# A change to a kernel

A Trainium2 kernel in Tile. Each change is traced through the code before it is run; then its result is given, and at the end why.

## The inputs

From the reference program:

~~~python
D_MODEL = 1024
BATCH = 1
SEQ = 512
DEPTH = 2
SSM_HEAD_DIM = 64
SSM_HEADS = D_MODEL // SSM_HEAD_DIM
SSM_WIDTH = SSM_HEADS * SSM_HEAD_DIM
SSM_GROUPS = 2
SSM_STATE = 128
SSM_CONV = 7
SSM_CHUNK = 128
ATTN_HEAD_DIM = 64
ATTN_HEADS = D_MODEL // ATTN_HEAD_DIM
ATTN_KV_HEADS = ATTN_HEADS // 4
ATTN_WIDTH = ATTN_HEADS * ATTN_HEAD_DIM
KV_WIDTH = ATTN_KV_HEADS * ATTN_HEAD_DIM
WINDOW = 128
ATTN_BLOCK = 128
KEY_SPAN = ATTN_BLOCK + 2 * WINDOW
REL_BUCKETS = 32
REL_MAX_DIST = 128
MIX_WIDTH = SSM_WIDTH + ATTN_WIDTH
D_FF = 256 * ((8 * D_MODEL // 3 + 255) // 256)
FFN_CONV = 3
NORM_EPS = 1e-6
BC_WIDTH = SSM_GROUPS * SSM_STATE
CONV_CH = SSM_WIDTH + 2 * BC_WIDTH
Z_END = SSM_WIDTH
XBC_END = Z_END + CONV_CH
DT_END = XBC_END + 2 * SSM_HEADS
Q_END = DT_END + ATTN_WIDTH
K_END = Q_END + KV_WIDTH
IN_COLS = K_END + KV_WIDTH
kernel_name = "hymba_ssd_swa_convffn_encoder"
_drawn_inputs = setup_inputs
def setup_inputs(seed: int = 0) -> dict:
    key = jax.random.key(seed)
    ks = jax.random.split(key, 20)
    f32 = jnp.float32
    def nrm(k, shape, scale):
        return jax.random.normal(k, shape, f32) * scale
    dt0 = jnp.exp(jax.random.uniform(ks[6], (DEPTH, 2, SSM_HEADS), f32,
                                     math.log(1e-3), math.log(1e-1)))
    return {
        "x": nrm(ks[0], (BATCH, SEQ, D_MODEL), 1.0),
        "rel_bias": nrm(ks[1], (REL_BUCKETS, ATTN_HEADS), 0.5),
        "norm1_w": 1.0 + nrm(ks[2], (DEPTH, D_MODEL), 0.05),
        "w_in": nrm(ks[3], (DEPTH, D_MODEL, IN_COLS), D_MODEL ** -0.5),
        "conv_w": nrm(ks[4], (DEPTH, SSM_CONV, CONV_CH), SSM_CONV ** -0.5),
        "conv_b": nrm(ks[5], (DEPTH, CONV_CH), 0.01),
        "dt_bias": dt0 + jnp.log(-jnp.expm1(-dt0)),
        "a_log": jnp.log(jax.random.uniform(ks[7], (DEPTH, 2, SSM_HEADS), f32, 1.0, 16.0)),
        "d_skip": 1.0 + nrm(ks[8], (DEPTH, SSM_HEADS), 0.1),
        "ssm_norm_w": 1.0 + nrm(ks[9], (DEPTH, SSM_WIDTH), 0.05),
        "attn_sink": nrm(ks[10], (DEPTH, ATTN_HEADS), 0.5),
        "w_out": nrm(ks[11], (DEPTH, MIX_WIDTH, D_MODEL), MIX_WIDTH ** -0.5),
        "norm2_w": 1.0 + nrm(ks[12], (DEPTH, D_MODEL), 0.05),
        "w_up": nrm(ks[13], (DEPTH, D_MODEL, 2 * D_FF), D_MODEL ** -0.5),
        "ffn_conv_w": nrm(ks[14], (DEPTH, FFN_CONV, D_FF), FFN_CONV ** -0.5),
        "ffn_conv_b": nrm(ks[15], (DEPTH, D_FF), 0.01),
        "w_down": nrm(ks[16], (DEPTH, D_FF, D_MODEL), D_FF ** -0.5),
        "final_norm_w": 1.0 + nrm(ks[17], (D_MODEL,), 0.05),
    }
def setup_inputs(seed=0):
    import zlib
    import numpy as np
    out = dict(_drawn_inputs(seed))
    spreads = {}
    factors = {'conv_b': 3.829, 'attn_sink': 8.0, 'ffn_conv_b': 8.0}
    for name, (base, spread) in spreads.items():
        noise = np.random.default_rng([zlib.crc32(name.encode()), seed]).standard_normal(out[name].shape)
        drawn = base * np.exp(spread * noise) if base else spread * noise
        out[name] = __import__('jax').numpy.asarray(drawn.astype(out[name].dtype))
    for name, factor in factors.items():
        out[name] = (out[name] * factor).astype(out[name].dtype)
    return out
~~~

## The kernel

This version passes the check below.

~~~python
from contextlib import ExitStack
import concourse.bass as bass
import concourse.tile as tile
from concourse import mybir
from concourse._compat import with_exitstack
F32 = mybir.dt.float32
F32R = mybir.dt.float32r
AF = mybir.ActivationFunctionType
ALU = mybir.AluOpType
PSUM = bass.MemoryType.PSUM
DRAM = bass.MemoryType.DRAM
P = 128
L = 512
NT = L // P
D = 1024
KT = D // P
DEPTH = 2
GROUPS = 2
GH = 8
HD = 64
SSM_W = 1024
X0 = 1024
B0 = 2048
C0 = 2304
DT0 = 2560
Q0 = 2592
K0 = 3616
V0 = 3872
NKV = 4
FF = 2816
FT = FF // P
SPAN = 384
NEG = -1.0e30
EPS = 1e-6
LAG = 2
TAIL = 3
WBUF = 3
RBUF = 3
RATE_A = 1.2
RATE_S = 1.4
@with_exitstack
def encoder_kernel(
    ctx: ExitStack,
    tc: tile.TileContext,
    x_in: bass.AP,
    rel_bias: bass.AP,
    norm1_w: bass.AP,
    w_in: bass.AP,
    conv_w: bass.AP,
    conv_b: bass.AP,
    dt_bias: bass.AP,
    a_log: bass.AP,
    d_skip: bass.AP,
    ssm_norm_w: bass.AP,
    attn_sink: bass.AP,
    w_out: bass.AP,
    norm2_w: bass.AP,
    w_up: bass.AP,
    ffn_conv_w: bass.AP,
    ffn_conv_b: bass.AP,
    w_down: bass.AP,
    final_norm_w: bass.AP,
    onehot: bass.AP,
    out: bass.AP,
):
    nc = tc.nc
    mm, turn128 = nc.tensor.matmul, nc.tensor.transpose
    V, S, G = nc.vector, nc.scalar, nc.gpsimd
    def f(ap):
        return ap.bitcast(F32)
    def pool(name, **kw):
        return tc.tile_pool(name=name, **kw)
    cp = ctx.enter_context(pool("const", bufs=1))
    rawp = ctx.enter_context(pool("raw", bufs=RBUF))
    wp = ctx.enter_context(pool("wsplit", bufs=WBUF))
    tp = ctx.enter_context(pool("acts", bufs=9))
    xp = ctx.enter_context(pool("stream", bufs=4))
    smp = ctx.enter_context(pool("small", bufs=4))
    dp = ctx.enter_context(pool("dram", bufs=1, space=DRAM))
    psd = ctx.enter_context(pool("psd", bufs=4, space=PSUM))
    pss = ctx.enter_context(pool("pss", bufs=4, space=PSUM))
    uid = [0]
    def nm(s):
        uid[0] += 1
        return f"{s}_{uid[0]}"
    def dense_bank():
        return psd.tile([P, 512], F32, tag="d", name=nm("pd"))
    def small_bank():
        return pss.tile([P, 512], F32, tag="s", name=nm("psm"))
    units = []
    raws = {}
    splits = {}
    order = {}
    scaled = {}
    pos = {"raw": 0, "split": 0}
    def take(key):
        idx = order[key]
        with tc.high_priority():
            prep_split(idx + WBUF)
            prep_raw(idx + WBUF + RBUF - 1)
        return splits.pop(key)
    def kcols(w, kt0, nkt, c0, ncol):
        return w[kt0 * P : (kt0 + nkt) * P, c0 : c0 + ncol].rearrange("(k p) c -> p k c", p=P)
    def multi_unit(w, kt0, nkt, cols):
        tot = sum(c[1] for c in cols)
        pieces = []
        off = 0
        for c0, ncol in cols:
            pieces.append((kt0, nkt, c0, ncol, off, tot))
            off += ncol
        return pieces
    def prep_raw(n):
        while pos["raw"] < min(n, len(units)):
            key, (w, pieces) = units[pos["raw"]]
            raw = rawp.tile([P, 1024], F32, tag="raw", name=nm("raw"))
            for kt0, nkt, c0, ncol, off, pitch in pieces:
                dst = raw[:, : nkt * pitch].rearrange("p (k c) -> p k c", k=nkt)
                nc.sync.dma_start(dst[:, :, off : off + ncol], kcols(w, kt0, nkt, c0, ncol))
            raws[key] = raw
            pos["raw"] += 1
    def prep_split(n):
        while pos["split"] < min(n, len(units)):
            prep_raw(pos["split"] + 1)
            key, (w, pieces) = units[pos["split"]]
            used = pieces[0][1] * pieces[0][5]
            raw = raws.pop(key)
            hi = wp.tile([P, 1024], F32R, tag="whi", name=nm("whi"))
            lo = wp.tile([P, 1024], F32R, tag="wlo", name=nm("wlo"))
            if key in scaled:
                n = used // len(scaled[key])
                for k, col in enumerate(scaled[key]):
                    ks, wcol = slice(k * n, (k + 1) * n), nprm[:, col, key[0] : key[0] + 1]
                    S.activation(hi[:, ks], raw[:, ks], AF.Copy, scale=wcol)
                    V.scalar_tensor_tensor(lo[:, ks], raw[:, ks], wcol, f(hi[:, ks]), ALU.mult, ALU.subtract)
            else:
                S.copy(hi[:, :used], raw[:, :used])
                V.tensor_tensor(lo[:, :used], raw[:, :used], f(hi[:, :used]), ALU.subtract)
            splits[key] = (hi, lo)
            pos["split"] += 1
    def add_unit(key, w, kt0, nkt, cols):
        order[key] = len(units)
        units.append((key, (w, multi_unit(w, kt0, nkt, cols))))
    for i in range(DEPTH):
        wi, wo, wu, wd = w_in[i], w_out[i], w_up[i], w_down[i]
        for j, (k0, n) in enumerate(((0, 3), (3, 3), (6, 2))):
            add_unit((i, "vdt", j), wi, k0, n, [(V0, 256), (DT0, 32)])
        def pair(name, cols):
            for j in range(2):
                add_unit((i, name, j), wi, 4 * j, 4, cols)
        pair("k", [(K0, 256)])
        for nme in ("bc0", "q0", "xa0", "q1", "xb0", "q2", "bc1", "q3", "xa1", "xb1"):
            g = int(nme[-1])
            if nme[0] == "q":
                pair(nme, [(Q0 + 256 * g, 256)])
            elif nme[0] == "b":
                pair(nme, [(B0 + P * g, P), (C0 + P * g, P)])
            else:
                pair(nme, [(X0 + 512 * g + 256 * (nme[1] == "b"), 256)])
        for g in range(GROUPS):
            for half in range(2):
                pair(f"z{g}{half}", [(512 * g + 256 * half, 256)])
        for half in range(2):
            for j in range(6):
                kt0 = (8 + 2 * j) if j < 4 else 2 * (j - 4)
                add_unit((i, f"o{half}", j), wo, kt0, 2, [(512 * half, 512)])
                if j >= 4:
                    scaled[i, f"o{half}", j] = (kt0, kt0 + 1)
        for j in range(4):
            add_unit((i, "o2", j), wo, 4 + j, 1, [(0, 1024)])
            scaled[i, "o2", j] = (4 + j,)
        for p in range(FT // 2):
            for nme, c0 in (("g", 0), ("u", FF)):
                for j in range(2):
                    add_unit((i, f"{nme}{p}", j), wu, 4 * j, 4, [(c0 + 256 * p, 256)])
        for j in range(FT):
            add_unit((i, "dn", j), wd, j, 1, [(0, 1024)])
    def tri(name, op, base, cm, step, src):
        t = cp.tile([P, P], F32R, name=name)
        G.affine_select(out=t, in_=src, pattern=[[step, P]], compare_op=op, fill=0.0, base=base, channel_multiplier=cm)
        return t
    x_dram = dp.tile([L, D], F32, name="x_dram")
    def stream_tile():
        return xp.tile([P, D], F32, tag="x4", name=nm("x4"))
    def load_x(src):
        tiles = [stream_tile() for _ in range(NT)]
        for t in range(NT):
            nc.sync.dma_start(tiles[t], src[t * P : (t + 1) * P, :])
        return tiles
    def norm_weight(npool, src):
        wb = npool.tile([P, D], F32, tag="wb", name=nm("wb"), bufs=2)
        nc.sync.dma_start(wb, src.unsqueeze(0).broadcast_to([P, D]))
        return wb
    start = ExitStack()
    start.enter_context(tc.manual_schedule())
    first = ctx.enter_context(ExitStack())
    npool0 = first.enter_context(pool("norm1_0", bufs=1, reuse_waits="tile", side="right"))
    x_sb = [stream_tile() for _ in range(NT)]
    wrow = npool0.tile([1, D], F32, name="wrow")
    nc.scalar.dma_start(wrow, norm1_w[0:1])
    nc.sync.dma_start(x_sb[0], x_in[0:P])
    for t in range(1, NT):
        nc.sync.dma_start(x_sb[t], x_in[t * P : (t + 1) * P])
        prep_raw(t)
    ones = cp.tile([P, P], F32, name="ones")
    G.memset(ones, 1.0)
    warm = cp.tile([P, 1], F32, name="warm")
    S.activation(warm, ones[:, 0:1], AF.Exp)
    ident = cp.tile([P, P], F32, name="ident")
    G.affine_select(out=ident, in_=ones, pattern=[[-1, P]], compare_op=ALU.is_equal, fill=0.0, base=0, channel_multiplier=1)
    mhalf = cp.tile([P, 1], F32, name="mhalf")
    G.memset(mhalf, -0.5)
    wb0 = npool0.tile([P, D], F32, name="wb0")
    for b in range(2):
        psw = small_bank()
        mm(psw, ones[0:1], wrow[:, 512 * b : 512 * b + 512], start=True, stop=True)
        V.tensor_copy(wb0[:, 512 * b : 512 * b + 512], psw)
    def load_toep(g):
        src = table[4 * g : 4 * g + 4].unsqueeze(0).broadcast_to([P, 4, 512])
        nc.gpsimd.dma_start(toep[g].rearrange("h p c -> p h c"), src)
    def setup():
        for dst, row, n, r in ((cprm, crow, 12, DEPTH * 8), (fprm, frow, FT, DEPTH * 4), (nprm, nrow, KT, DEPTH)):
            ps = small_bank()
            pv = ps[:, : n * r].rearrange("p (a b) -> p a b", a=n)
            for j in range(n):
                turn128(pv[:, j, :], row[:, j * P : (j + 1) * P], ident[:r, :r])
            V.tensor_copy(dst, pv)
    def mm3(o, lh, ll, rh, rl, start, stop):
        mm(o, lh, rh, start=start, stop=False)
        mm(o, lh, rl, start=False, stop=False)
        mm(o, ll, rh, start=False, stop=stop)
    def act_tile(dt=F32R):
        return tp.tile([P, 4, L], dt, tag="t8", name=nm("t8"))
    def rstd_of(ss, n, width=1):
        ms = smp.tile([P, width], F32, tag=f"ms{width}", name=nm("ms"))
        G.tensor_scalar(ms, ss, 1.0 / n, EPS, ALU.mult, ALU.add)
        rs = smp.tile([P, width], F32, tag=f"rs{width}", name=nm("rs"))
        G.tensor_tensor(rs, ms, mhalf.broadcast_to([P, width]), ALU.pow)
        return rs
    first_xn = {}
    def first_square(t):
        xn = npool0.tile([P, D], F32, tag="xn", name=nm("xn"), bufs=3)
        ss = smp.tile([P, 1], F32, tag="ss1", name=nm("ss"))
        S.activation(xn, x_sb[t], AF.Square, scale=1.0 / 32.0, accum_out=ss)
        rs = smp.tile([P, 1], F32, tag="rs1", name=nm("rs"))
        G.tensor_scalar(rs, ss, EPS, None, ALU.add)
        G.tensor_tensor(rs, rs, mhalf, ALU.pow)
        first_xn[t] = xn, rs
    def first_scale(t):
        xn, rs = first_xn[t]
        for b in range(2):
            cs = slice(512 * b, 512 * b + 512)
            V.scalar_tensor_tensor(xn[:, cs], x_sb[t][:, cs], rs, wb0[:, cs], ALU.mult, ALU.mult)
    def first_turn(t):
        for b in range(2):
            turn_split(first_xn[t][0], t, b, hT)
    def turn_split(xn, t, b, dst):
        ps = small_bank()
        pv = ps.rearrange("p (k c) -> p k c", k=4)
        for j in range(4):
            kt = 4 * b + j
            turn128(pv[:, j, :], xn[:, kt * P : (kt + 1) * P], ident)
        h, l = dst[b]
        hs, ls = h[:, :, t * P : (t + 1) * P], l[:, :, t * P : (t + 1) * P]
        S.copy(hs, pv)
        V.tensor_tensor(ls, pv, f(hs), ALU.subtract)
    def norm_token(npool, t, wb, dst):
        xn = npool.tile([P, D], F32, tag="xn", name=nm("xn"), bufs=4)
        ss = smp.tile([P, 2], F32, tag="ss", name=nm("ss"))
        halves = [slice(512 * b, 512 * b + 512) for b in range(2)]
        for b, cs in enumerate(halves):
            sq = xn[:, cs]
            if dst is None and b == 0:
                G.tensor_tensor(sq, x_sb[t][:, cs], wb[:, cs], ALU.mult)
                sq = npool.tile([P, 512], F32, tag="sq", name=nm("sq"), bufs=2)
            S.activation(sq, x_sb[t][:, cs], AF.Square, scale=1.0 / 32.0, accum_out=ss[:, b : b + 1])
        rs = smp.tile([P, 1], F32, tag="rs1", name=nm("rs"))
        G.tensor_scalar(rs, ss[:, 0:1], ss[:, 1:2], EPS, ALU.add, ALU.add)
        G.tensor_tensor(rs, rs, mhalf, ALU.pow)
        for b, cs in enumerate(halves):
            if dst is None:
                if b == 0:
                    S.mul(xn[:, cs], xn[:, cs], rs)
                else:
                    V.scalar_tensor_tensor(xn[:, cs], x_sb[t][:, cs], rs, wb[:, cs], ALU.mult, ALU.mult)
                nc.sync.dma_start(out[t * P : (t + 1) * P, cs], xn[:, cs])
            elif b == 0:
                V.scalar_tensor_tensor(xn[:, cs], x_sb[t][:, cs], rs, wb[:, cs], ALU.mult, ALU.mult)
            else:
                S.mul(xn[:, cs], x_sb[t][:, cs], rs)
                G.tensor_tensor(xn[:, cs], xn[:, cs], wb[:, cs], ALU.mult)
        if dst is None:
            return
        for b in range(2):
            turn_split(xn, t, b, dst)
    def ws_part(key, j, acts, banks, w=None, sl=slice(0, L)):
        hi, lo = w or take(key + (j,))
        hv = hi.rearrange("p (k c) -> p k c", k=4)
        lv = lo.rearrange("p (k c) -> p k c", k=4)
        ah, al = acts[j]
        for c in range(2):
            cs = slice(c * P, (c + 1) * P)
            for k in range(4):
                mm3(
                    banks[c][:, sl],
                    hv[:, k, cs],
                    lv[:, k, cs],
                    ah[:, k, sl],
                    al[:, k, sl],
                    start=(j == 0 and k == 0),
                    stop=(j == 1 and k == 3),
                )
    def ws_pair(key, acts, parts=1):
        banks = [dense_bank() for _ in range(2)]
        if parts == 1:
            for j in range(2):
                ws_part(key, j, acts, banks)
        else:
            ws = [take(key + (j,)) for j in range(2)]
            n = L // parts
            for p in range(parts):
                for j in range(2):
                    ws_part(key, j, acts, banks, ws[j], slice(p * n, (p + 1) * n))
        return banks
    def bc_last(ap, n):
        return ap.unsqueeze(2).broadcast_to([P, ap.shape[1], n])
    def conv(dst, src, taps, bias, nt):
        half = nt // 2
        S.activation(dst, src, AF.Identity, bias=bias, scale=taps[half])
        for k in range(nt):
            d = k - half
            if d == 0:
                continue
            lo, hi = max(0, -d), min(L, L - d)
            V.scalar_tensor_tensor(dst[:, lo:hi], src[:, lo + d : hi + d], taps[k], dst[:, lo:hi], ALU.mult, ALU.add)
    class Side:
        def __init__(self):
            self.steps = []
            self.credit = 0.0
        def run(self, gen, rate):
            for _ in gen:
                self.credit = min(self.credit + rate, 2.0)
                while self.credit >= 1.0 and self.steps:
                    self.credit -= 1.0
                    self.steps.pop(0)()
        def finish(self):
            while self.steps:
                self.steps.pop(0)()
    hT = [(act_tile(), act_tile()) for _ in range(2)]
    t_le = tri("t_le", ALU.is_ge, 0, -1, 1, ones)
    t_ge = tri("t_ge", ALU.is_ge, 0, 1, -1, ones)
    t_gt = tri("t_gt", ALU.is_gt, 0, 1, -1, ones)
    t_lt = tri("t_lt", ALU.is_gt, 0, -1, 1, ones)
    behind = t_gt.bitcast(mybir.dt.int32)
    def bcast(name, src, width):
        t = cp.tile([P, width], F32, name=name)
        nc.sync.dma_start(t, src.unsqueeze(0).broadcast_to([P, width]))
        return t
    dtb_all = bcast("dtb_all", dt_bias.rearrange("a b c -> (a b c)"), DEPTH * 32)
    alog_all = bcast("alog_all", a_log.rearrange("a b c -> (a b c)"), DEPTH * 32)
    skip_all = bcast("skip_all", d_skip.rearrange("a b -> (a b)"), DEPTH * 16)
    sink_all = bcast("sink_all", attn_sink.rearrange("a b -> (a b)"), DEPTH * 16)
    expa_all = cp.tile([P, DEPTH * 32], F32, name="expa_all")
    cprm = cp.tile([P, 12, DEPTH * 8], F32, name="cprm")
    fprm = cp.tile([P, FT, DEPTH * 4], F32, name="fprm")
    nprm = cp.tile([P, KT, DEPTH], F32, name="nprm")
    table = dp.tile([16, 512], F32, name="table")
    sums = [dp.tile([NT, 32, P], F32, name=f"sums{i}") for i in range(DEPTH)]
    toep = [dp.tile([4, P, 512], F32, name=f"toep{g}") for g in range(NKV)]
    setupx = ctx.enter_context(ExitStack())
    fp0 = setupx.enter_context(pool("setup", bufs=1, reuse_waits="tile", side="right"))
    rb = fp0.tile([32, 32], F32, name="rb")
    oh = fp0.tile([32, 512], F32, name="oh")
    tb = fp0.tile([32, 512], F32, name="tb")
    G.memset(rb, 0.0)
    G.memset(tb, NEG)
    nc.gpsimd.dma_start(rb[:, :16], rel_bias)
    nc.gpsimd.dma_start(oh, onehot)
    crow = fp0.tile([DEPTH * 8, 1536], F32, name="crow")
    frow = fp0.tile([DEPTH * 4, FF], F32, name="frow")
    nrow = fp0.tile([DEPTH, SSM_W], F32, name="nrow")
    for i in range(DEPTH):
        nc.sync.dma_start(crow[8 * i : 8 * i + 7], conv_w[i])
        nc.sync.dma_start(crow[8 * i + 7 : 8 * i + 8], conv_b[i : i + 1])
        nc.sync.dma_start(frow[4 * i : 4 * i + 3], ffn_conv_w[i])
        nc.sync.dma_start(frow[4 * i + 3 : 4 * i + 4], ffn_conv_b[i : i + 1])
    nc.sync.dma_start(nrow, ssm_norm_w)
    def bias_table():
        ps_tb = small_bank()
        mm(ps_tb[:32, :], rb, oh, start=True, stop=True)
        V.tensor_copy(tb[:, 127:384], ps_tb[:32, 127:384])
        nc.gpsimd.dma_start(table, tb[:16, :])
        load_toep(0)
    for i in range(DEPTH):
        side = Side()
        with ExitStack() as mix:
            ep = mix.enter_context(pool(f"mixer_{i}", bufs=1, reuse_waits="tile"))
            def g_ws(key, acts, done):
                banks = [dense_bank() for _ in range(2)]
                for j in range(2):
                    ws_part(key, j, acts, banks)
                    if j == 1:
                        done(banks)
                    yield
            v_sb = ep.tile([P, NT, 256], F32, name=nm("v"))
            own = ep.tile([P, NT, 2, 16], F32, name=nm("own"))
            dts = ep.tile([P, NT, 32], F32, name=nm("dts"))
            ex = ep.tile([P, 6, NT, 16], F32, name=nm("ex"))
            sd = ep.tile([P, 2, NT, 16], F32, name=nm("sd"))
            run = ep.tile([P, NT, 2, 16], F32, name=nm("run"))
            xdt = ep.tile([P, NT, 32], F32, name=nm("xdt"))
            vb = [dense_bank() for _ in range(NT)]
            def vdt(t, j):
                k0, n = ((0, 3), (3, 3), (6, 2))[j]
                hv, lv = (w[:, : n * 288].rearrange("p (k c) -> p k c", k=n) for w in vw[j])
                sl = slice(t * P, (t + 1) * P)
                for k in range(n):
                    kt = k0 + k
                    ah, al = hT[kt // 4]
                    mm3(vb[t][:, :288], ah[:, kt % 4, sl], al[:, kt % 4, sl], hv[:, k], lv[:, k], kt == 0, kt == KT - 1)
                if j == 2:
                    S.copy(v_sb[:, t, :], vb[t][:, :256])
                    V.tensor_tensor(xdt[:, t, :], vb[t][:, 256:288], dtb_all[:, 32 * i : 32 * i + 32], ALU.add)
            if i == 0:
                first_square(0)
                first_scale(0)
                first_square(1)
                prep_split(1)
                first_turn(0)
                first_scale(1)
                vw = [splits.pop((i, "vdt", 0))]
                vdt(0, 0)
                first_square(2)
                prep_split(2)
                first_turn(1)
                vw.append(splits.pop((i, "vdt", 1)))
                vdt(0, 1)
                vdt(1, 0)
                vdt(1, 1)
                first_scale(2)
                first_square(3)
                prep_split(3)
                prep_raw(WBUF + RBUF)
                vw.append(splits.pop((i, "vdt", 2)))
                first_turn(2)
                first_scale(3)
                vdt(0, 2)
                vdt(1, 2)
                bias_table()
                vdt(2, 0)
                first_turn(3)
                vdt(3, 0)
                prep_split(4)
                vdt(2, 1)
                vdt(3, 1)
                prep_split(5)
                vdt(2, 2)
                vdt(3, 2)
                S.activation(expa_all, alog_all, AF.Exp)
            else:
                vw = [take((i, "vdt", j)) for j in range(3)]
                for t, j in ((t, j) for t in range(NT) for j in range(3)):
                    vdt(t, j)
            sp_e, sp_w, sp_w2, sp_a = (ep.tile([P, NT, 32], F32, name=nm("sp")) for _ in range(4))
            def dt_step():
                V.scalar_tensor_tensor(sp_e, xdt, -1.0, xdt, ALU.mult, ALU.min)
                S.activation(sp_e, sp_e, AF.Exp)
                V.tensor_scalar(sp_w, sp_e, 2.0, None, ALU.add)
                V.reciprocal(sp_w, sp_w)
                V.tensor_tensor(sp_w, sp_w, sp_e, ALU.mult)
                V.tensor_tensor(sp_w2, sp_w, sp_w, ALU.mult)
                V.tensor_scalar(sp_a, sp_w2, 1.0 / 17.0, None, ALU.mult)
                for n in (15, 13, 11, 9, 7, 5, 3):
                    V.scalar_tensor_tensor(sp_a, sp_a, 1.0 / n, sp_w2, ALU.add, ALU.mult)
                V.scalar_tensor_tensor(sp_a, sp_a, 1.0, sp_w, ALU.add, ALU.mult)
                V.tensor_scalar(dts, xdt, 0.0, None, ALU.max)
                V.scalar_tensor_tensor(dts, sp_a, 2.0, dts, ALU.mult, ALU.add)
                V.scalar_tensor_tensor(
                    sp_e,
                    dts,
                    -1.0,
                    expa_all[:, 32 * i : 32 * i + 32].unsqueeze(1).broadcast_to([P, NT, 32]),
                    ALU.mult,
                    ALU.mult,
                )
            def dt_sums():
                ps = small_bank()
                cum = ps[:, : 6 * 64].rearrange("p (n c h) -> p n c h", n=6, c=NT)
                for n, (m, o) in enumerate(
                    ((f(t_le), 0), (f(t_gt), 0), (f(t_ge), 16), (f(t_lt), 16), (ones, 0), (ones, 16))
                ):
                    mm(cum[:, n], m, sp_e[:, :, o : o + 16], start=True, stop=True)
                S.activation(ex, cum, AF.Exp)
                for d in range(2):
                    S.copy(run[:, :, d], cum[:, 2 * d])
                V.tensor_tensor(sd[:, 0], ex[:, 1], dts[:, :, 0:16], ALU.mult)
                V.tensor_tensor(sd[:, 1], ex[:, 3], dts[:, :, 16:32], ALU.mult)
            def dt_rows():
                psr = small_bank()
                for c in range(NT):
                    turn128(psr[:32, c * P : (c + 1) * P], run[:, c].rearrange("p d h -> p (d h)"), ident)
                runT = ep.tile([32, NT, P], F32, name=nm("runT"))
                V.tensor_copy(runT, psr[:32].rearrange("p (c l) -> p c l", c=NT))
                nc.gpsimd.dma_start(sums[i].rearrange("c r l -> r c l"), runT)
            def dt_own():
                V.tensor_scalar(sp_w, dts, 1e-37, None, ALU.max)
                S.activation(sp_a, sp_w, AF.Ln)
                S.activation(sp_w2, sp_a, AF.Exp, scale=-1.0)
                V.tensor_tensor(sp_w, sp_w, sp_w2, ALU.mult)
                V.scalar_tensor_tensor(sp_a, sp_w, -1.0, sp_a, ALU.add, ALU.add)
                V.tensor_tensor(
                    own.rearrange("p c d h -> p c (d h)"), sp_a, run.rearrange("p c d h -> p c (d h)"), ALU.subtract
                )
                V.tensor_tensor(own[:, :, 1], own[:, :, 1], own[:, :, 0], ALU.subtract)
            if i == 0:
                setup()
                setupx.close()
                first.close()
            else:
                dt_step()
            mixA = []
            apx = ExitStack()
            ap = apx.enter_context(pool(f"attn_{i}", bufs=1, reuse_waits="tile"))
            kst_h, kst_l = act_tile(), act_tile()
            def k_done(kb):
                for h in range(NKV):
                    r = (h % 2) * HD
                    src = kb[h // 2][r : r + HD, :]
                    for o in (0, HD):
                        S.copy(kst_h[o : o + HD, h], src)
                    for o in (0, HD):
                        V.tensor_tensor(kst_l[o : o + HD, h], src, f(kst_h[r : r + HD, h]), ALU.subtract)
            keys = g_ws((i, "k"), hT, k_done)
            if i == 0:
                next(keys)
                dt_step()
                for _ in keys:
                    pass
                start.close()
            else:
                side.run(keys, 0)
            class Item:
                pass
            def attn_scores(it):
                g, n = it.g, it.n
                it.j0 = P if n == 0 else 0
                it.j1 = 2 * P if n == NT - 1 else SPAN
                it.k0 = (n - 1) * P + it.j0
                it.w = w = it.j1 - it.j0
                sink4 = sink_all[:, 16 * i + 4 * g : 16 * i + 4 * g + 4]
                m4 = smp.tile([P, 4], F32, tag="m4", name=nm("m4"))
                s4 = ap.tile([P, 4, SPAN + 2], F32, tag="s4", name=nm("s4"), bufs=3)
                G.tensor_copy(s4[:, :, w], sink4)
                for h in range(4):
                    ps = small_bank()
                    q = it.qst[h][:, n * P : (n + 1) * P]
                    mm(ps[:, :w], q, kst_h[:, g, it.k0 : it.k0 + w], start=True, stop=False)
                    mm(ps[:, :w], q, kst_l[:, g, it.k0 : it.k0 + w], start=False, stop=True)
                    V.tensor_tensor_reduce(
                        out=s4[:, h, :w],
                        in0=ps[:, :w],
                        in1=it.bias[h // 2][:, h % 2, it.j0 : it.j1],
                        scale=1.0,
                        scalar=sink4[:, h : h + 1],
                        op0=ALU.add,
                        op1=ALU.max,
                        accum_out=m4[:, h : h + 1],
                    )
                nm4 = smp.tile([P, 4], F32, tag="nm4", name=nm("nm4"))
                V.tensor_scalar(nm4, m4, -1.0, None, ALU.mult)
                den = smp.tile([P, 4], F32, tag="den", name=nm("den"))
                for h in range(4):
                    S.activation(
                        s4[:, h, : w + 1], s4[:, h, : w + 1], AF.Exp, bias=nm4[:, h : h + 1], accum_out=den[:, h : h + 1]
                    )
                rd = smp.tile([P, 4], F32, tag="rd", name=nm("rd"))
                V.reciprocal(rd, den)
                for h in range(4):
                    if h % 2:
                        S.mul(s4[:, h, :w], s4[:, h, :w], rd[:, h : h + 1])
                    else:
                        V.tensor_scalar(s4[:, h, :w], s4[:, h, :w], rd[:, h : h + 1], None, ALU.mult)
                it.s4 = s4
            def attn_turn(it):
                it.pts = []
                for b in range(it.w // P):
                    ps = small_bank()
                    for h in range(4):
                        c = ((h % 2) * 2 + h // 2) * P
                        turn128(ps[:, c : c + P], it.s4[:, h, b * P : (b + 1) * P], ident)
                    pt = ap.tile([P, 512], F32, tag="pt", name=nm("pt"), bufs=4)
                    S.copy(pt, ps)
                    it.pts.append(pt)
            def attn_values(it):
                po = small_bank()
                nb = it.w // P
                for b in range(nb):
                    for c in range(2):
                        mm(
                            po[c * HD : (c + 1) * HD, :256],
                            v_sb[:, it.k0 // P + b, it.g * HD : (it.g + 1) * HD],
                            it.pts[b][:, c * 256 : (c + 1) * 256],
                            start=(b == 0),
                            stop=(b == nb - 1),
                        )
                S.copy(it.mix[:, :, it.n * P : (it.n + 1) * P], po[:, :256].rearrange("p (k c) -> p k c", k=2))
            line = []
            def attn_push(it):
                line.append(it)
                k = len(line)
                if k >= LAG + 2 and line[k - LAG - 2]:
                    attn_values(line[k - LAG - 2])
                if k >= LAG + 1 and line[k - LAG - 1]:
                    attn_turn(line[k - LAG - 1])
                if it:
                    attn_scores(it)
            def g_q(g):
                def done(qb):
                    qst = []
                    for h in range(4):
                        q = ap.tile([P, L], F32R, tag="qst", name=nm("q"), bufs=8)
                        r = (h % 2) * HD
                        src = qb[h // 2][r : r + HD, :]
                        S.mul(q[r : r + HD], src, HD ** -0.5)
                        V.scalar_tensor_tensor(
                            q[HD - r : 2 * HD - r], src, HD ** -0.5, f(q[r : r + HD]), ALU.mult, ALU.subtract
                        )
                        qst.append(q)
                    mixA.append(stream_tile().rearrange("p (k c) -> p k c", k=2))
                    items = []
                    for n in range(NT):
                        it = Item()
                        it.g, it.n, it.qst, it.mix = g, n, qst, mixA[g]
                        items.append(it)
                    def first(items=items):
                        bias = []
                        for b in range(2):
                            bt = ap.tile([P, 2, SPAN], F32, tag="bias", name=nm("bias"), bufs=2)
                            src = bass.AP(
                                tensor=toep[g].tensor,
                                offset=toep[g].offset + 2 * b * P * 512 + 127,
                                ap=[[511, P], [P * 512, 2], [1, SPAN]],
                            )
                            nc.gpsimd.dma_start(bt, src)
                            bias.append(bt)
                        if i == 0 and g < NKV - 1:
                            load_toep(g + 1)
                        for it in items:
                            it.bias = bias
                    first()
                    for it in items:
                        side.steps.append(lambda it=it: attn_push(it))
                yield from g_ws((i, f"q{g}"), hT, done)
            turns = []
            def flush():
                while turns:
                    turns.pop(0)()
            def xbc(g, r):
                def stage(banks, cts, dsts):
                    for bank, ct, dst in zip(banks, cts, dsts):
                        prm = cprm[:, ct, 8 * i : 8 * i + 8]
                        conv(dst, bank, [prm[:, k : k + 1] for k in range(7)], prm[:, 7:8], 7)
                    for dst in dsts:
                        S.activation(dst, dst, AF.Silu)
                def bc_done(banks):
                    bT = ep.tile([P, L], F32, tag="xT", name=nm("bT"), bufs=2)
                    cT = ep.tile([P, L], F32, tag="cT", name=nm("cT"), bufs=2)
                    stage(banks, (8 + g, 10 + g), (bT, cT))
                    r.update(bT=bT, cT=cT)
                    turns.append(bc_turn)
                def bc_turn():
                    bT, cT = r["bT"], r["cT"]
                    ps = small_bank()
                    for c in range(NT):
                        turn128(ps[:, c * P : (c + 1) * P], bT[:, c * P : (c + 1) * P], ident)
                    bk = ep.tile([P, L], F32, tag="bk", name=nm("bk"), bufs=2)
                    S.copy(bk, ps)
                    cb = ep.tile([P, L], F32, tag="cb", name=nm("cb"), bufs=2)
                    ps = small_bank()
                    for c in range(NT):
                        sl = slice(c * P, (c + 1) * P)
                        mm(ps[:, sl], bT[:, sl], cT[:, sl], start=True, stop=True)
                    S.copy(cb, ps)
                    own_cb = smp.tile([P, NT], F32, tag="own_cb", name=nm("own_cb"))
                    for c in range(NT):
                        sl = slice(c * P, (c + 1) * P)
                        junk = ep.tile([P, P], F32, tag="junk", name=nm("junk"), bufs=1)
                        V.scalar_tensor_tensor(
                            junk, ps[:, sl], 1.0, ident, ALU.mult, ALU.mult, accum_out=own_cb[:, c : c + 1]
                        )
                    skf = ep.tile([P, NT, GH], F32, tag="skf", name=nm("skf"), bufs=2)
                    V.tensor_tensor(skf, dts[:, :, 16 + GH * g : 16 + GH * g + GH], bc_last(own_cb, GH), ALU.mult)
                    V.tensor_tensor(
                        skf,
                        skf,
                        skip_all[:, 16 * i + GH * g : 16 * i + GH * g + GH].unsqueeze(1).broadcast_to([P, NT, GH]),
                        ALU.add,
                    )
                    r.update(bk=bk, cb=cb, skf=skf)
                def x_done(b, banks):
                    flush()
                    if b == 0:
                        r["xk"] = act_tile(F32)
                    xk = r["xk"]
                    xTs = [ep.tile([P, L], F32, tag="xT", name=nm("xT"), bufs=2) for _ in range(2)]
                    stage(banks, (4 * g + 2 * b, 4 * g + 2 * b + 1), xTs)
                    for c2, xT in enumerate(xTs):
                        def turn(xT=xT, col=(2 * b + c2) * P):
                            ps = small_bank()
                            for c in range(NT):
                                turn128(ps[:, c * P : (c + 1) * P], xT[:, c * P : (c + 1) * P], ident)
                            S.copy(xk[:, :, col : col + P], ps.rearrange("p (c k) -> p c k", c=NT))
                        turns.append(turn)
                def bc_first(banks):
                    flush()
                    bc_done(banks)
                return [g_ws((i, f"bc{g}"), hT, bc_first)] + [
                    g_ws((i, f"{nme}{g}"), hT, lambda banks, b=b: x_done(b, banks)) for b, nme in enumerate(("xa", "xb"))
                ]
            def g_z(g, r):
                sz = act_tile(F32)
                r["sz"] = sz
                for half in range(2):
                    ws = [take((i, f"z{g}{half}", j)) for j in range(2)]
                    cs = slice(256 * half, 256 * half + 256)
                    for tp in range(2):
                        bank = dense_bank()
                        for t in (2 * tp, 2 * tp + 1):
                            o = bank[:, (t % 2) * 256 : (t % 2) * 256 + 256]
                            sl = slice(t * P, (t + 1) * P)
                            for kt in range(KT):
                                hv, lv = (w.rearrange("p (k c) -> p k c", k=4)[:, kt % 4] for w in ws[kt // 4])
                                ah, al = hT[kt // 4]
                                mm3(o, ah[:, kt % 4, sl], al[:, kt % 4, sl], hv, lv, kt == 0, kt == KT - 1)
                        flush()
                        S.activation(sz[:, 2 * tp : 2 * tp + 2, cs], bank.rearrange("p (t c) -> p t c", t=2), AF.Silu)
                        yield
            mixS = [None, None]
            def ssd_steps(sp, g, r):
                h0 = GH * g
                xk, bk, cT, cb, skf = (r[k] for k in ("xk", "bk", "cT", "cb", "skf"))
                def s2(tag, bufs):
                    return sp.tile([P, 512], F32, tag=tag, name=nm(tag), bufs=bufs)
                def v3(t):
                    return t.rearrange("p (h c) -> p h c", h=GH)
                def v4(t):
                    return t.rearrange("p (h c) -> p h c", h=4)
                prev = [{}, {}]
                def states(step):
                    for d in range(2):
                        c = step if d == 0 else NT - 1 - step
                        nxt = c + 1 if d == 0 else c - 1
                        xf = s2("xf", 2)
                        V.tensor_tensor(v3(xf), v3(xk[:, c]), bc_last(sd[:, d, c, h0 : h0 + GH], HD), ALU.mult)
                        st = s2("st", 6)
                        if step:
                            G.tensor_tensor(v3(st), v3(prev[d][c]), bc_last(ex[:, 4 + d, c, h0 : h0 + GH], HD), ALU.mult)
                        ps = small_bank()
                        mm(ps, bk[:, c * P : (c + 1) * P], xf, start=True, stop=True)
                        if step:
                            V.tensor_tensor(st, st, ps, ALU.add)
                        else:
                            S.copy(st, ps)
                        prev[d][nxt] = st
                rows, ems, pys = {}, {}, {}
                def fetch(u):
                    c, hq = u // 2, 2 * g + u % 2
                    rw = sp.tile([P, 2, 4, P], F32, tag="rows", name=nm("rows"), bufs=3)
                    src = bass.AP(
                        tensor=sums[i].tensor,
                        offset=sums[i].offset + (c * 32 + 4 * hq) * P,
                        ap=[[0, P], [16 * P, 2], [1, 4 * P]],
                    )
                    nc.gpsimd.dma_start(rw.rearrange("p d h l -> p d (h l)"), src)
                    rows[u] = rw
                def decay(u):
                    c, hh = u // 2, h0 + 4 * (u % 2)
                    rw = rows.pop(u)
                    for h in range(4):
                        S.activation(rw[:, 1, h], rw[:, 1, h], AF.Identity, bias=own[:, c, 1, hh + h : hh + h + 1])
                    V.copy_predicated(rw[:, 0], behind.unsqueeze(1).broadcast_to([P, 4, P]), rw[:, 1])
                    for h in range(4):
                        S.activation(rw[:, 0, h], rw[:, 0, h], AF.Exp, bias=own[:, c, 0, hh + h : hh + h + 1])
                    em = s2("em", 3)
                    V.tensor_tensor(
                        v4(em), rw[:, 0], cb[:, c * P : (c + 1) * P].unsqueeze(1).broadcast_to([P, 4, P]), ALU.mult
                    )
                    ems[u] = em
                def inner(u):
                    c, half = u // 2, u % 2
                    if half == 0:
                        pys[c] = small_bank()
                    for h in range(4):
                        hc = (4 * half + h) * HD
                        mm(
                            pys[c][:, hc : hc + HD],
                            ems[u][:, h * P : (h + 1) * P],
                            xk[:, c, hc : hc + HD],
                            start=True,
                            stop=True,
                        )
                def outer(c):
                    y = s2("y", 2)
                    G.tensor_tensor(v3(y), v3(xk[:, c]), bc_last(skf[:, c], HD), ALU.mult)
                    for d in range(2):
                        if c not in prev[d]:
                            continue
                        po = small_bank()
                        mm(po, cT[:, c * P : (c + 1) * P], prev[d][c], start=True, stop=True)
                        yo = s2("yo", 2)
                        V.tensor_tensor(v3(yo), v3(po), bc_last(ex[:, 2 * d, c, h0 : h0 + GH], HD), ALU.mult)
                        G.tensor_tensor(y, y, yo, ALU.add)
                    V.tensor_tensor(y, y, pys[c], ALU.add)
                    sz = r["sz"]
                    V.tensor_tensor(sz[:, c], sz[:, c], y, ALU.mult)
                    ss = smp.tile([P, 1], F32, tag="gss", name=nm("gss"))
                    S.activation(y, sz[:, c], AF.Square, accum_out=ss)
                    rss[c] = rstd_of(ss, 512)
                rss = {}
                def turn(c):
                    sz = r["sz"]
                    if mixS[g] is None:
                        mixS[g] = (act_tile(), act_tile())
                    V.tensor_scalar(sz[:, c], sz[:, c], rss[c], None, ALU.mult)
                    ps = small_bank()
                    pv = ps.rearrange("p (k c) -> p k c", k=4)
                    for j in range(4):
                        turn128(pv[:, j], sz[:, c, j * P : (j + 1) * P], ident)
                    h, l = (m[:, :, c * P : (c + 1) * P] for m in mixS[g])
                    S.copy(h, pv)
                    V.tensor_tensor(l, pv, f(h), ALU.subtract)
                def step(k):
                    if k + 1 in range(8):
                        fetch(k + 1)
                    if k - 1 in range(NT - 1):
                        states(k - 1)
                    if k - 2 in range(8):
                        inner(k - 2)
                    if k - 1 in range(8):
                        decay(k - 1)
                    c, odd = divmod(k - 2, 2)
                    if odd and c in range(NT):
                        outer(c)
                return [lambda k=k: step(k) for k in range(-1, 10)] + [lambda c=c: turn(c) for c in range(NT)]
            r0, r1 = {}, {}
            xs0, xs1 = xbc(0, r0), xbc(1, r1)
            dense = [xs0[0], g_q(0), xs0[1], g_q(1), xs0[2], g_q(2), xs1[0], g_q(3), xs1[1], xs1[2]]
            later = {1: dt_sums, 3: dt_rows, 5: dt_own}
            for n, gen in enumerate(dense):
                side.run(gen, RATE_A if n > 1 else 0)
                if n in later:
                    later[n]()
                if n == 7:
                    side.steps += [lambda: attn_push(None)] * (LAG + 1)
            flush()
            side.finish()
            apx.close()
            spx = ExitStack()
            sp = spx.enter_context(pool(f"ssd_{i}", bufs=1, reuse_waits="tile"))
            side.steps += ssd_steps(sp, 0, r0)
            side.run(g_z(0, r0), RATE_S)
            side.run(g_z(1, r1), RATE_S)
            mixT = []
            for b in range(2):
                h, l = act_tile(), act_tile()
                for k in range(4):
                    a = mixA[2 * b + k // 2][:, k % 2]
                    S.copy(h[:, k], a)
                    V.tensor_tensor(l[:, k], a, f(h[:, k]), ALU.subtract)
                mixT.append((h, l))
            side.steps += ssd_steps(sp, 1, r1)
            x_sb = load_x(x_in if i == 0 else x_dram)
            def g_out(half):
                banks = [dense_bank() for _ in range(NT)]
                for j in range(6):
                    hi, lo = take((i, f"o{half}", j))
                    hv = hi.rearrange("p (k c) -> p k c", k=2)
                    lv = lo.rearrange("p (k c) -> p k c", k=2)
                    for t in range(NT):
                        for k in range(2):
                            kt = 2 * j + k
                            ah, al = mixT[kt // 4] if kt < 8 else mixS[0]
                            sl = slice(t * P, (t + 1) * P)
                            mm3(banks[t], ah[:, kt % 4, sl], al[:, kt % 4, sl], hv[:, k], lv[:, k], kt == 0, kt == 11)
                    if j == 5:
                        for t in range(NT):
                            xs = x_sb[t][:, half * 512 : half * 512 + 512]
                            V.tensor_tensor(xs, xs, banks[t], ALU.add)
                    yield
            for half in range(2):
                side.run(g_out(half), RATE_S)
            side.finish()
            spx.close()
        def token_outer(key, nkt, acts, after):
            banks = [(dense_bank(), small_bank()) for _ in range(NT)]
            def part(t, kts, ws):
                sl = slice(t * P, (t + 1) * P)
                for half in range(2):
                    for kt, (hi, lo) in zip(kts, ws):
                        ah, al = acts(kt)
                        cs = slice(512 * half, 512 * half + 512)
                        mm3(banks[t][half], ah[:, sl], al[:, sl], hi[:, cs], lo[:, cs], kt == 0, kt == nkt - 1)
            for kt in range(nkt - TAIL):
                w = take(key + (kt,))
                for t in range(NT):
                    part(t, (kt,), (w,))
            kts = range(nkt - TAIL, nkt)
            last = [take(key + (kt,)) for kt in kts]
            for t in range(NT):
                part(t, kts, last)
                for half in range(2):
                    xs = x_sb[t][:, half * 512 : half * 512 + 512]
                    V.tensor_tensor(xs, xs, banks[t][half], ALU.add)
                if t:
                    after(t - 1)
            after(NT - 1)
        with ExitStack() as ffn:
            fp = ffn.enter_context(pool(f"ffn_{i}", bufs=1, reuse_waits="tile"))
            h2 = [(act_tile(), act_tile()) for _ in range(2)]
            wb = norm_weight(fp, norm2_w[i])
            token_outer(
                (i, "o2"),
                4,
                lambda kt: (mixS[1][0][:, kt], mixS[1][1][:, kt]),
                lambda t: norm_token(fp, t, wb, h2),
            )
            p_sb = []
            for ft in range(0, FT, 4):
                if ft + 4 <= FT:
                    pt = act_tile(F32)
                    p_sb += [pt[:, k] for k in range(4)]
                else:
                    p_sb += [fp.tile([P, L], F32, name=nm("p")) for _ in range(FT - ft)]
            for p in range(FT // 2):
                gb = ws_pair((i, f"g{p}"), h2, 2 if p == 0 else 1)
                sg = []
                for c in range(2):
                    ft = 2 * p + c
                    prm = fprm[:, ft, 4 * i : 4 * i + 4]
                    s = fp.tile([P, L], F32, tag="sg", name=nm("sg"), bufs=4)
                    conv(s, gb[c], [prm[:, k : k + 1] for k in range(3)], prm[:, 3:4], 3)
                    S.activation(s, s, AF.Silu)
                    sg.append(s)
                ub = ws_pair((i, f"u{p}"), h2)
                for c in range(2):
                    V.tensor_tensor(p_sb[2 * p + c], sg[c], ub[c], ALU.mult)
            cache = {}
            def p_split(kt):
                if kt not in cache:
                    h = fp.tile([P, L], F32R, tag="ph", name=nm("ph"), bufs=3)
                    l = fp.tile([P, L], F32R, tag="pl", name=nm("pl"), bufs=3)
                    S.copy(h, p_sb[kt])
                    V.tensor_tensor(l, p_sb[kt], f(h), ALU.subtract)
                    cache[kt] = (h, l)
                return cache[kt]
            lastw = i == DEPTH - 1
            wb = norm_weight(fp, final_norm_w if lastw else norm1_w[i + 1])
            hT = None if lastw else [(act_tile(), act_tile()) for _ in range(2)]
            def after(t):
                norm_token(fp, t, wb, hT)
                if not lastw:
                    nc.sync.dma_start(x_dram[t * P : (t + 1) * P, :], x_sb[t])
            token_outer((i, "dn"), FT, p_split, after)
_INS = [
    "x", "rel_bias", "norm1_w", "w_in", "conv_w", "conv_b", "dt_bias", "a_log", "d_skip", "ssm_norm_w",
    "attn_sink", "w_out", "norm2_w", "w_up", "ffn_conv_w", "ffn_conv_b", "w_down", "final_norm_w",
]
def _onehot():
    import numpy as np
    starts = (12, 16, 23, 32, 46, 64, 91)
    oh = np.zeros((32, 512), np.float32)
    for m in range(127, 384):
        rel = m - 255
        n = abs(rel)
        b = n if n < 8 else 8 + sum(n >= s for s in starts)
        oh[b + (16 if rel > 0 else 0), m] = 1.0
    return oh
def kernel(**inputs):
    import numpy as _np
    import concourse.bacc as _bacc
    import concourse.tile as _tile
    from concourse import mybir as _mybir
    from concourse.bass_utils import run_bass_kernel_spmd as _run
    nc = _bacc.Bacc("TRN2", target_bir_lowering=False, num_devices=1)
    arrays, args = {}, []
    given = {name: _np.ascontiguousarray(inputs[name]) for name in _INS}
    given["x"] = given["x"].reshape(L, D)
    given["onehot"] = _onehot()
    for name, a in given.items():
        arrays[f"in_{name}_dram"] = a
        args.append(nc.dram_tensor(f"in_{name}_dram", a.shape, _mybir.dt.from_np(a.dtype), kind="ExternalInput").ap())
    args.append(nc.dram_tensor("out_0_dram", (L, D), F32, kind="ExternalOutput").ap())
    with _tile.TileContext(nc) as tc:
        encoder_kernel(tc, *args)
    r = _run(nc, [arrays], core_ids=[0])
    return r.results[0]["out_0_dram"].reshape(1, L, D)
~~~

## The check

Each version is built for the chip and then run in the instruction-level simulator with its race detector on. The run must end, and the outputs must be finite and agree with the reference within bounds. A version can fail by a data race, a semaphore race, a deadlock, NaN or inf, wrong values, a read of memory that it has not written, or a refusal by the build. The simulator fills memory that was never written with NaN and refuses most reads of bytes that still belong to an earlier tile. Tile gives a tile its slot at its first write; tiles of one tag take their slots in the order in which the code first writes them, while other ready work may be reordered; a deadlock over slots is found when the kernel is built.

## Change 1, to the kernel above

~~~diff
--- before.py
+++ after.py
@@ -764,7 +764,7 @@
                 rows, ems, pys = {}, {}, {}
                 def fetch(u):
                     c, hq = u // 2, 2 * g + u % 2
-                    rw = sp.tile([P, 2, 4, P], F32, tag="rows", name=nm("rows"), bufs=3)
+                    rw = sp.tile([P, 2, 4, P], F32, tag="rows", name=nm("rows"), bufs=4)
                     src = bass.AP(
                         tensor=sums[i].tensor,
                         offset=sums[i].offset + (c * 32 + 4 * hq) * P,
@@ -829,8 +829,8 @@
                     S.copy(h, pv)
                     V.tensor_tensor(l, pv, f(h), ALU.subtract)
                 def step(k):
-                    if k + 1 in range(8):
-                        fetch(k + 1)
+                    if k + 2 in range(8):
+                        fetch(k + 2)
                     if k - 1 in range(NT - 1):
                         states(k - 1)
                     if k - 2 in range(8):
@@ -840,7 +840,7 @@
                     c, odd = divmod(k - 2, 2)
                     if odd and c in range(NT):
                         outer(c)
-                return [lambda k=k: step(k) for k in range(-1, 10)] + [lambda c=c: turn(c) for c in range(NT)]
+                return [lambda k=k: step(k) for k in range(-2, 10)], [lambda c=c: turn(c) for c in range(NT)]
             r0, r1 = {}, {}
             xs0, xs1 = xbc(0, r0), xbc(1, r1)
             dense = [xs0[0], g_q(0), xs0[1], g_q(1), xs0[2], g_q(2), xs1[0], g_q(3), xs1[1], xs1[2]]
@@ -856,7 +856,8 @@
             apx.close()
             spx = ExitStack()
             sp = spx.enter_context(pool(f"ssd_{i}", bufs=1, reuse_waits="tile"))
-            side.steps += ssd_steps(sp, 0, r0)
+            steps0, turns0 = ssd_steps(sp, 0, r0)
+            side.steps += steps0
             side.run(g_z(0, r0), RATE_S)
             side.run(g_z(1, r1), RATE_S)
             mixT = []
@@ -867,7 +868,8 @@
                     S.copy(h[:, k], a)
                     V.tensor_tensor(l[:, k], a, f(h[:, k]), ALU.subtract)
                 mixT.append((h, l))
-            side.steps += ssd_steps(sp, 1, r1)
+            steps1, turns1 = ssd_steps(sp, 1, r1)
+            side.steps += steps1[:3] + turns0 + steps1[3:] + turns1
             x_sb = load_x(x_in if i == 0 else x_dram)
             def g_out(half):
                 banks = [dense_bank() for _ in range(NT)]
~~~

### Trace

1. The diff in order, six hunks.
   - `fetch`: tag `rows` goes from `bufs=3` to `bufs=4`; the tile is [P,2,4,P] F32.
   - `step`: `fetch(k + 1)` becomes `fetch(k + 2)`.
   - The return: steps now run over `range(-2, 10)`, 12 closures instead of 11, and the four `turn` closures come back as a separate list.
   - Group 0: only `steps0` is queued before `g_z`; `turns0` is held.
   - Group 1: the queue receives `steps1[:3] + turns0 + steps1[3:] + turns1`.
   - Affected by the move: `mixS[0]` (tag `t8`, pool `acts`), `sz` of group 0, `rss`, and small PSUM banks.

2. Does the fourth rows slot fit? One tile takes 2·4·128·4 = 4096 bytes per partition. The `ssd` pool becomes rows 16384, xf 4096, st 12288, em 6144, y 4096, yo 4096 = 47104 bytes. The `attn` pool, which occupied the place after `mixer` until `apx.close()`, holds s4 3·4·386·4 = 18528, pt 8192, bias 2·2·384·4 = 6144, qst 8·2048 = 16384 = 49248 bytes. The passing kernel places that larger pool on the same open pools, so 47104 fits where 49248 did.

3. Are four slots enough for the longer lead? Row u is fetched at k = u−2 and popped in `decay(u)` at k = u+1.
   - First trips: k=−2 fetches 0, k=−1 fetches 1, k=0 fetches 2, k=1 fetches 3 and decays 0.
   - Middle, k=4: fetch 6 is written before decay 3, so rows 3, 4, 5, 6 are live, which is four.
   - Last: k=5 fetches 7; k=8 decays 7.

   The fifth tile, row 4 at k=2, needs the slot of row 0, whose last reader (the em multiply in `decay(0)`) was emitted at k=1. No slot cycle arises. `sums[i]` is written in `dt_rows` (n=3 of `dense`), well before the first fetch.

4. Do the new k values misfire elsewhere in `step`? At k=−2, `divmod(-4,2)` is (−2,0), even, so nothing. At k=−1, `divmod(-3,2)` is (−2,1), odd, but −2 is not in `range(4)`. `states` and `inner` get negative arguments that their range tests reject. So `steps1[:3]` (k = −2, −1, 0) contains only `fetch(0)`, `fetch(1)` and `fetch(2)`; it creates no `rss` or `sz` write that could disturb the held turns.

5. The remaining question is the order of `turns0` against its consumer. `g_out` reads `ah, al = mixT[kt // 4] if kt < 8 else mixS[0]`. With `kt = 2*j + k`, kt ≥ 8 begins at j=4, and there the loop `for t in range(NT)` reads all four 128-column ranges of both `mixS[0]` tiles. The only writer is `turn(c)`: `S.copy(h, pv)` and the subtraction into `l`, each for columns c·128 to c·128+127. Hence all four turns must be emitted before j=4 of half 0. Whether they are depends on `Side.run`, so the credit is counted next.

6. Credit on reaching `g_z`. A `Side` is new per layer; keys (in layer 1; layer 0 does not run them through `side`) and dense n=0,1 use rate 0, leaving credit 0. `g_q(0)` queues 4 steps at n=1. From n=2 each generator yields twice at 1.2.
   - n=2: credits 0.2, 0.4 (2 popped).
   - n=3: 0.6, 0.8 (4 popped; 4 more queued).
   - n=4: 2.0 pops two leaving 0, then 0.2 (7).
   - n=5: 0.4, 0.6 (9 of 12).
   - n=6: 0.8, then 2.0 pops two, leaving 0 (12 of 12).
   - n=7: first yield finds no step, credit 1.2; second is capped at 2.0 and pops two of the new four, leaving 0. Three `None` pushes are then queued.
   - n=8: 0.2, 0.4. n=9: 0.6, 0.8.

   `side.finish()` drains the last step and leaves credit at about 0.8. A rounding error in n=4..6 is absorbed at n=7 by the cap.

7. The two `g_z` generators yield 4 times each at 1.4.
   - Pops: cap 2.0 gives 2 (credit 0), 1 (0.4), 1 (0.8), cap gives 2 (0), 1 (0.4), 1 (0.8), 2 (0), 1 (0.4).
   - The total is 11.

   Before the change, the queue held 11 steps and 4 turns, so exactly the turns were left. Now `steps0` has 12 entries, so the closure k=9 (which runs `outer(3)`) is still queued, with credit 0.4.

8. The queue entering `g_out(0)` is therefore: step 9 of group 0, three fetch steps of group 1, turns0 c=0..3, then the rest. Turn 3 is the eighth entry. Yields:
   - after j=0, credit 1.8 pops 1: step 9 (0.8 left);
   - after j=1, capped 2.0 pops 2: fetch steps 0 and 1 (0 left);
   - after j=2, 1.4 pops 1: fetch step 2 (0.4);
   - after j=3, 1.8 pops 1: `turn(0)` (0.8).

   Five closures have run. In the old order the same five pops would have covered all four turns plus one further step.

9. What j=4 meets. `turn(0)` has set `mixS[0]` and written columns 0..127, so the tuple unpack succeeds. At t=1, `sl` is columns 128..255, and `mm3(banks[t], ah[:, kt % 4, sl], ...)` reads bytes of that tile that no instruction emitted so far writes. The same holds at t=2 and t=3. After j=4, turns 1 and 2 are popped; j=5 still reads t=3 before turn 3.

10. Can a scheduler dependence rescue those reads? Tile derives dependencies from the accesses recorded in traced order, so a later `turn(1)` copy becomes a write after the matmul's read, ordered behind it. The reads have no earlier writer to wait on. The `high_priority` context in `take` covers weight preparation only.

11. What do those bytes hold? Pool `acts` has 9 slots. At this point xk0's uses have ended with `outer(3)`; live are xk1, sz0, sz1 and the four mixT tiles. The two `mixS[0]` tiles therefore take recycled slots, such as those of a kst tile and xk0. Columns 128..511 still belong to an earlier tile, and the simulator refuses such a read; it is not a fill value that would first travel into an output. The same schedule repeats in layer 1, but layer 0 is reached first.

12. Other places. `turns0` reads `rss[c]`; `rss[3]` comes from step 9, ahead of it in the queue. The lambdas bind group 0's own `rss`, `r` and `g`, so `turns0` writes the right tiles. Group 1's turns are drained by `side.finish()` before `token_outer` reads `mixS[1]`. No slot deadlock shows: mixS[1] is first written after sz0 and xk1 have had their last readers emitted.

13. Weighing: space, rows slots and indices close. The held turns do not: five pops occur before j=4 and eight are needed. This follows from fixed Python counts, on every schedule. The forecast is a read of `mixS[0]` columns not yet written, still holding an earlier tile's data, in the first layer's `g_out(0)`.

Verdict before the run: it reads memory that it has not written, or goes out of bounds (chance of passing: 4 in 100).

### Result

The version read memory that it had not written, or went out of bounds.

~~~text
RuntimeError: Attempt to read data for sbuf tensor t8_1168_4433 (id: 995) accessed memory that's potentially conflicting with
  - t8_13_124 (line 232, id: 22)
~~~

## Trying a fix

Steps 8, 9 and 11 found this fault: `g_out(0)` reaches j=4 with only `turn(0)` run. The refused tensor `t8_1168_4433` has the `t8` tag of `mixS[0]` and is likely one of its two tiles; the conflicting `t8_13_124` is an earlier tile of that tag. The repair must bring all four `turns0` before j=4.

~~~diff
--- before.py
+++ after.py
@@ -870,5 +870,7 @@
                 mixT.append((h, l))
             steps1, turns1 = ssd_steps(sp, 1, r1)
-            side.steps += steps1[:3] + turns0 + steps1[3:] + turns1
+            for lead in steps1[:3]:
+                lead()
+            side.steps += turns0 + steps1[3:] + turns1
             x_sb = load_x(x_in if i == 0 else x_dram)
             def g_out(half):
~~~

The three fetch steps spend no credit, so the five pops before j=4 are step 9 of group 0 and all four turns. The margin is zero closures, but each credit stays at least 0.2 from a threshold. The early fetches reuse rows 4 to 6, whose decays were emitted by k=7; they need nothing from `outer(3)`. `xk0` is still last read before `mixS[0]` is written. A hidden slot cycle is the remaining risk. Chance of passing: 91 in 100.

The patched version passed the check.

The pass confirms that the order was the fault and shows no slot cycle; the patched version was not run on a chip. The patch cures it, giving up the queued interleaving of three fetch steps: they now run at once, before `load_x`. "Each credit stays at least 0.2 from a threshold" fails in step 6, where n=4 lands at 2.0, harmlessly. A longer `steps0` would break the zero margin again.

## Why change 1 failed

The deciding rule comes from the code and the check: a read traced before its writer has nothing to wait for, and most reads of bytes still belonging to an earlier tile, these matmul reads included, are refused. Before the change, 11 queued steps met 11 pops in the two `g_z`, so the four turns were next in line and fitted in the five pops before j=4.

A chip would be harmed: the matmuls would take stale values as mixer activations (not run).

The trace in hindsight. Steps 7 to 9 decided it: 11 pops against 12 steps, then five pops where eight were needed.

Step 1 is false in "six hunks": the diff has five. Step 11 is off in "those of a kst tile and xk0": the conflicting tile is `t8_13`, and counting `nm` calls (four `x4`, three `raw`, two `psm`, then `hT`) makes it the lo tile of layer 0's `hT[1]`. The slot was a guess there, but the recycled-slot reasoning held.

The space and row counts recount correctly. So do the credits, except that in floating point step 6's sum at n=4 can fall just below 2.0: n=6 then ends at 11 of 12 and the first yield of n=7 pops the twelfth. The state after n=7 is the same, as step 6's last sentence allows.

The failing run bears out step 10, that no scheduling rescues the reads, and step 11's choice of a stale tile over fill. The patched version passed, so no second fault was hidden behind this one in the check.

To carry over. When a change lengthens or reorders a queue drained by a credit counter, recount the pops up to each consumer emitted outside the queue, and check that every writer's closure has run before it.
